# A change to a kernel

A Trainium2 kernel in Tile. Each change is traced through the code before it is run; then its result is given, and at the end why.

## The inputs

From the reference program:

~~~python
D_MODEL = 1024
BATCH = 1
SEQ = 1024
DEPTH = 2
CHUNK = 64
N_A_LAYERS = DEPTH // 2
N_B_LAYERS = DEPTH - N_A_LAYERS
A_HEADS = 8
A_HEAD_K = 128
A_HEAD_V = 128
A_QK_WIDTH = A_HEADS * A_HEAD_K
A_V_WIDTH = A_HEADS * A_HEAD_V
A_CONV = 4
A_CONV_WIDTH = 2 * A_QK_WIDTH + A_V_WIDTH
A_IN_WIDTH = 2 * A_QK_WIDTH + 2 * A_V_WIDTH + 2 * A_HEADS
B_HEADS = 16
B_HEAD_DIM = 64
B_WIDTH = B_HEADS * B_HEAD_DIM
LEFT_CHUNKS = 8
BAND = (LEFT_CHUNKS + 1) * CHUNK
REL_CLIP = 256
FFN_DIM = 2816
FFN_CONV = 3
EPS = 1e-6
NEG_INF = -1e30
kernel_name = "yoco_gdn_chunkattn_convffn"
_drawn_inputs = setup_inputs
def setup_inputs(seed: int = 0) -> dict:
    key = jax.random.key(seed)
    ks = jax.random.split(key, 22)
    def nrm(k, shape, scale):
        return jax.random.normal(k, shape, jnp.float32) * scale
    dt = jnp.exp(jax.random.uniform(ks[5], (N_A_LAYERS, A_HEADS), jnp.float32,
                                    minval=math.log(1e-3), maxval=math.log(1e-1)))
    return {
        "x": nrm(ks[0], (BATCH, SEQ, D_MODEL), 1.0),
        "a_norm": 1.0 + nrm(ks[1], (N_A_LAYERS, D_MODEL), 0.02),
        "a_w_in": nrm(ks[2], (N_A_LAYERS, D_MODEL, A_IN_WIDTH), D_MODEL ** -0.5),
        "a_conv": nrm(ks[3], (N_A_LAYERS, A_CONV, A_CONV_WIDTH), A_CONV ** -0.5),
        "a_A_log": jnp.log(jax.random.uniform(ks[4], (N_A_LAYERS, A_HEADS), jnp.float32, minval=1.0, maxval=16.0)),
        "a_dt_bias": dt + jnp.log(-jnp.expm1(-dt)),
        "a_out_norm": 1.0 + nrm(ks[6], (N_A_LAYERS, A_HEAD_V), 0.02),
        "a_w_out": nrm(ks[7], (N_A_LAYERS, A_V_WIDTH, D_MODEL), A_V_WIDTH ** -0.5),
        "kv_norm": 1.0 + nrm(ks[8], (D_MODEL,), 0.02),
        "w_kv": nrm(ks[9], (D_MODEL, 2 * B_WIDTH), D_MODEL ** -0.5),
        "b_norm": 1.0 + nrm(ks[10], (N_B_LAYERS, D_MODEL), 0.02),
        "b_w_q": nrm(ks[11], (N_B_LAYERS, D_MODEL, B_WIDTH), D_MODEL ** -0.5),
        "b_rel_bias": nrm(ks[12], (N_B_LAYERS, B_HEADS, 2 * REL_CLIP + 1), 0.1),
        "b_w_out": nrm(ks[13], (N_B_LAYERS, B_WIDTH, D_MODEL), B_WIDTH ** -0.5),
        "f_norm": 1.0 + nrm(ks[14], (DEPTH, D_MODEL), 0.02),
        "f_w_up": nrm(ks[15], (DEPTH, D_MODEL, 2 * FFN_DIM), D_MODEL ** -0.5),
        "f_conv": nrm(ks[16], (DEPTH, FFN_CONV, 2 * FFN_DIM), FFN_CONV ** -0.5),
        "f_conv_b": nrm(ks[17], (DEPTH, 2 * FFN_DIM), 0.01),
        "f_w_down": nrm(ks[18], (DEPTH, FFN_DIM, D_MODEL), FFN_DIM ** -0.5),
        "final_norm": 1.0 + nrm(ks[19], (D_MODEL,), 0.02),
    }
def setup_inputs(seed=0):
    import zlib
    import numpy as np
    out = dict(_drawn_inputs(seed))
    spreads = {}
    factors = {'a_out_norm': 4.458,
     'kv_norm': 8.0,
     'b_norm': 8.0,
     'b_rel_bias': 7.741,
     'f_norm': 2.961,
     'f_conv_b': 6.054,
     'final_norm': 2.838}
    for name, (base, spread) in spreads.items():
        noise = np.random.default_rng([zlib.crc32(name.encode()), seed]).standard_normal(out[name].shape)
        drawn = base * np.exp(spread * noise) if base else spread * noise
        out[name] = __import__('jax').numpy.asarray(drawn.astype(out[name].dtype))
    for name, factor in factors.items():
        out[name] = (out[name] * factor).astype(out[name].dtype)
    return out
~~~

## The kernel

This version passes the check below. Parts that the changes do not touch are left out, as marked.

~~~python
from collections import deque
from contextlib import ExitStack
import concourse.bass as bass
import concourse.tile as tile
from concourse import mybir
from concourse.masks import make_identity
from concourse._compat import with_exitstack
F32 = mybir.dt.float32
F32R = mybir.dt.float32r
I32 = mybir.dt.int32
AF = mybir.ActivationFunctionType
ALU = mybir.AluOpType
AX = mybir.AxisListType
P = 128
SEQ = 1024
KT = 8
HALF = 512
NH_A = 8
NH_B = 16
FP = 22
# ... lines 21 to 38 left out
):
    nc = tc.nc
    SB = dict(reuse_waits="tile")
    PS = dict(space=bass.MemoryType.PSUM, reuse_waits="tile")
    const = ctx.enter_context(tc.tile_pool(name="const", bufs=1))
    actp = ctx.enter_context(tc.tile_pool(name="actp", bufs=1))
# ... lines 45 to 69 left out
    epst = const.tile([P, 1], F32, name="epst")
# ... lines 71 to 79 left out
    def split_w(raw, shape, fold=None, on_act=False):
        n = 4 if fold is not None and not on_act else 1
        cut = [slice(i * shape[1] // n, (i + 1) * shape[1] // n) for i in range(n)]
# ... lines 83 to 89 left out
        hi = wp.tile(shape, F32R, name="whi", tag="whi")
        lo = wp.tile(shape, F32R, name="wlo", tag="wlo")
# ... lines 92 to 95 left out
    def load_w(src, c0, k0=0, nk=KT, w=P, fold=None, on_act=False):
        shape = [P, nk, w]
        raw = wp.tile(shape, F32, name="wraw", tag="wraw", bufs=2)
        nc.sync.dma_start(out=raw, in_=src[k0 * P : (k0 + nk) * P, c0 : c0 + w].rearrange("(k p) m -> p k m", p=P))
        return split_w(raw, shape, fold, on_act)
    def dense(ps, wt, wcol, rh, rl, ks, s, first=True, last=True):
        hi, lo = wt
# ... lines 103 to 109 left out
    def hs(s):
        return slice(s * HALF, (s + 1) * HALF)
# ... lines 112 to 174 left out
    def dense_gen(load, post):
        wt = load()
        for s in range(2):
            ps = pacc.tile([P, HALF], F32, name="acc", tag="acc", bufs=3)
            for i in range(KT):
                dense(ps, wt, 0, xh, xl, FULL[i : i + 1], s, first=i == 0, last=i == KT - 1)
                yield
            post(s, ps)
    def split_act(dst, src, s, k):
        nc.scalar.copy(dst[0][k][s], src)
        (nc.vector if k % 2 == 0 else nc.gpsimd).tensor_tensor(dst[1][k][s], src, dst[0][k][s].bitcast(F32), op=ALU.subtract)
    rsn = const.tile([P, 2, 8], F32, name="rsn")
    def sum_in_acts(s):
        return actp.tile([P, HALF], F32, name="nacc", tag=f"xl5_{s}")
    env = {"acc": sum_in_acts}
# ... lines 190 to 201 stand in the diff
        rs = rsn[:, s]
        nc.scalar.activation(rs, pss[:, 0:8], AF.Sqrt, scale=1.0 / SEQ, bias=epst)
# ... lines 204 to 220 stand in the diff
        def start():
            act_tiles((0, 1), acts)
            wv.mark("acts")
            for s in range(2):
                for k in range(soon):
                    early(k, s)
            return
            yield
        def go_on():
            begin()
            for k in range(soon, n):
# ... lines 232 to 234 left out
            yield
        def sums(jobs):
            jobs = [(wt, s, h[m][:, hs(s)], alloc(), m) for wt, m, s in jobs]
            begun = False
            for wt, s, hm, ps, m in jobs:
                begun = residual(m, s, hm, ps)
                if begun:
                    yield
            for i in range(n):
                for wt, s, hm, ps, m in jobs:
                    dense(ps, wt, 0, *acts, ks[i : i + 1], s, first=i == 0 and not begun, last=i == n - 1)
                    yield
            for wt, s, hm, ps, m in jobs:
                if begun:
                    nc.vector.tensor_copy(hm, ps)
                else:
                    nc.vector.tensor_tensor(hm, ps, hm, op=ALU.add)
        def first_parts():
            a, b = [load_w(w, m * P, nk=n) for m in range(2)]
            yield from sums([(a, 0, 0), (a, 0, 1), (b, 1, 0)])
            yield from sums([(b, 1, 1)])
        def part(m, halves):
            wt = load_w(w, m * P, nk=n)
            for s in halves:
                yield from sums([(wt, m, s)])
        def rest(s):
            w_ = 1024 // (KT - n)
            it = norm_steps(h, s, g, normed, keep=True)
            for c in range(KT - n):
                wt = load_w(w, c * w_, k0=n, nk=KT - n, w=w_)
                for m in range(c * w_ // P, (c + 1) * w_ // P):
                    ps = alloc()
                    dense(ps, wt, m * P - c * w_, *acts, [(k - n, k) for k in range(n, KT)], s)
                    yield
                    nc.vector.tensor_tensor(h[m][:, hs(s)], ps, h[m][:, hs(s)], op=ALU.add)
                    nc.sync.dma_start(out=d_r[m][:, hs(s)], in_=h[m][:, hs(s)])
                    next(it)
# ... lines 272 to 274 left out
            def go():
                t0 = wv.now
                next(it)
                yield
                wv.late.append((lambda: True, lambda: t0 + 3, it))
# ... lines 280 to 295 left out
    pacc = main_ps.enter_context(tc.tile_pool(name="pacc", bufs=3, **PS))
    pchain = main_ps.enter_context(tc.tile_pool(name="pchain", bufs=2, **PS))
    paux = main_ps.enter_context(tc.tile_pool(name="paux", bufs=3, **PS))
# ... lines 299 to 302 left out
    with ExitStack() as ph:
        wp = ph.enter_context(tc.tile_pool(name="wp0", bufs=2, **SB))
        dp = ph.enter_context(tc.tile_pool(name="dp", bufs=1, **SB))
# ... lines 306 to 311 left out
        dq = early_dp.enter_context(tc.tile_pool(name="dq", bufs=1, side="right", **SB))
# ... lines 313 to 333 left out
        def project(m, dst, key, need=()):
            dd = []
            def post(s, ps):
                if s == 0:
                    dd.append(dst())
                    dd.append(dp.tile([P, 4], F32, name="halo", tag="halo", bufs=2))
# ... lines 340 to 420 left out
        def invert_blocks(g):
            d_m, d_u = d_ms[g], d_us[g]
            B = dq.tile([64, 32, 32], F32, name="B", tag="B", bufs=1)
            tmp = dq.tile([64, 1024], F32, name="Btmp", tag="Btmp", bufs=1)
            nc.sync.dma_start(out=B, in_=d_m.rearrange("a s c b j i -> (a s c b) j i"))
            nc.gpsimd.memset(B.rearrange("p j i -> p (j i)")[:, 0:1024:33], 1.0)
            def column(i):
                t_ = tmp[:, 0 : i * i].rearrange("p (c j) -> p c j", c=i)
# ... lines 429 to 446 left out
        def merge(hd, s):
# ... lines 448 to 459 left out
            X = dp.tile([P, 4, 32], F32, name="X", tag="X", bufs=1)
# ... lines 461 to 571 left out
        def take_x(i):
            if i % 2 == 0:
                t_ = dp.tile([P, 2, SEQ], F32, name="xt", tag="kq", bufs=4)
                x_tiles.extend(t_[:, j] for j in range(2))
            nc.sync.dma_start(out=x_tiles[i], in_=x[i * P : (i + 1) * P, :])
        def norm_x(i):
            t_ = x_tiles[i]
            jk = dq.tile([P, SEQ], F32, name="xj", tag="vT", bufs=2)
# ... lines 580 to 661 left out
                    ps = pacc.tile([P, HALF], F32, name="acc", tag="acc", bufs=3)
# ... lines 663 to 702 left out
        def after(key, n):
            return lambda: wv.at[key] + n
# ... lines 705 to 723 left out
        ring = []
        def spare():
            if not ring:
                for _ in range(2):
                    t_ = dp.tile([P, 2, SEQ], F32, name="spare", tag="kq", bufs=4)
# ... lines 729 to 732 left out
        env["aux"] = lambda name: paux.tile([P, HALF], F32, name=name, tag="pa")
# ... lines 734 to 753 left out
        with tc.manual_schedule(engines={mybir.EngineType.PE}):
# ... lines 755 to 761 left out
            for _ in range((1, 1, 2, 0)[1]):
                gate_z(next(zs))
# ... lines 764 to 766 left out
            for g in range(4):
                if g < 2:
                    queue_kq(g + 2)
                    queue_v(g + 2)
                    for _ in range((1, 1, 2, 0)[2 + g]):
                        gate_z(next(zs))
                if g == 2:
                    for hd in zs:
                        gate_z(hd)
                    acts, normed, tails = queue_out(
                        a_w_out, h, 6, 6, d_r0, add_x, early_yz, wv.has(("chain", 2, 1)), lambda s: wv.has(("act", 6, s), ("act", 7, s)), g_f[:, 0],
                        lambda: pacc.tile([P, HALF], F32, name="acco", tag="acc", bufs=3),
# ... lines 779 to 783 left out
            for g in range(4):
                for s in range(2):
                    wv.until(wv.has(*[(w, hd, s) for w in ("prep", "merged") for hd in pair(g)]), *((2, 1.0, 0.8) if g + s == 0 else (1.4, 1.2, 1.2)))
                    for c in range(4 * s, 4 * s + 4):
                        its = [step(hd, c, st, *parts[hd, s], Us[hd, s]) for hd in pair(g)]
                        while its:
                            for it in list(its):
                                try:
                                    next(it)
                                except StopIteration:
                                    its.remove(it)
# ... lines 795 to 799 left out
    def two_tiles(wts, tail):
        pss = [[pacc.tile([P, HALF], F32, name="acc", tag="u", bufs=4) for _ in range(2)] for _ in wts]
        for s in range(2):
            for n, (ps, wt) in enumerate(zip(pss, wts)):
                for i in range(KT):
                    dense(ps[s], wt, 0, xh, xl, FULL[i : i + 1], s, first=i == 0, last=i == KT - 1)
                    if (n, i) in ((0, 6), (1, 3)):
                        next(tail, None)
            for _ in tail:
                pass
            yield pss
    def ffn(layer, h, hp, xs, tail, d_r, last):
        w_up, w_dn = f_w_up[layer], f_w_down[layer]
        sub, add = ALU.subtract, ALU.add
        tt = lambda eng, o, a, b, op: eng.tensor_tensor(o, a, b, op=op)
# ... lines 815 to 822 stand in the diff
            jobs.setdefault(max(i, 0), []).append((rank, f))
        def cut(src, ring):
            hi, lo = [wf.tile([P, HALF], F32R, name=ring + x, tag=ring + x, bufs=3 if ring == "u" else 2) for x in "hl"]
            nc.scalar.copy(hi, src)
            tt(nc.gpsimd, lo, src, hi.bitcast(F32), sub)
            return hi, lo
        def triple(ps, w, x, cw, first, last):
            mm(ps, w[0][:, cw], x[0], start=first, stop=False, skip_group_check=True)
            mm(ps, w[0][:, cw], x[1], start=False, stop=False, skip_group_check=True)
            mm(ps, w[1][:, cw], x[0], start=False, stop=last, skip_group_check=True)
        kc = [slice(k * P, (k + 1) * P) for k in range(4)]
        lo4, hi4 = range(4), range(4, 8)
        own = lambda ks, s: [(xs[0][k][s], xs[1][k][s]) for k in ks]
# ... lines 836 to 862 stand in the diff
            k0, m = 4 * (q % 10 - 1), j if q < 20 else FP + j
            nc.sync.dma_start(out=t_, in_=w_up[k0 * P : (k0 + 4) * P, m * P : (m + 1) * P].rearrange("(k p) m -> p k m", p=P))
            raw[j, q] = t_.rearrange("p k m -> p (k m)")
        def operand(j, n):
            a = lambda q: raw[j, q]
            if n == 7:
                tt(nc.vector, a(21), a(11), a(21), sub)
            elif n == 6:
                tt(nc.vector, a(21), a(22), a(21), sub)
            elif n == 5:
                tt(nc.vector, a(11), a(21), a(11), add)
            elif n == 3:
                tt(nc.vector, a(12), a(12), a(21), sub)
            ops[j, n] = cut(a({1: 11, 2: 12, 7: 21, 6: 21, 5: 11, 4: 22, 3: 12}[n]), "u")
        pre, conv_t, hid, keep, bank = {}, {}, {}, {}, {}
# ... lines 878 to 881 left out
        def taps(j, v, step, c0=0, c1=SEQ):
            w, m = cf[:, layer, FP * v + j, :], FP * v + j
            if (j, v) not in conv_t:
                conv_t[j, v] = tp.tile([P, SEQ], F32, name=("gate", "val")[v], tag=("gate", "val")[v])
            t_, p_ = conv_t[j, v], pre[j][v]
            if step == 0:
                nc.scalar.activation(t_[:, c0:c1], p_[:, c0:c1], AF.Identity, scale=w[:, 2:3], bias=cfb[:, layer, m : m + 1])
            else:
                a = max(c0, step)
                nc.vector.scalar_tensor_tensor(t_[:, a:c1], p_[:, a - step : c1 - step], w[:, 2 - step : 3 - step], t_[:, a:c1], op0=ALU.mult, op1=ALU.add)
        def silu(j, c0=0, c1=SEQ):
            nc.scalar.activation(conv_t[j, 0][:, c0:c1], conv_t[j, 0][:, c0:c1], AF.Silu)
        def gated(j, c0=0, c1=SEQ):
            tt(nc.vector, conv_t[j, 1][:, c0:c1], conv_t[j, 1][:, c0:c1], conv_t[j, 0][:, c0:c1], ALU.mult)
        def hidden(j, c0=0, c1=SEQ):
            if j not in hid:
                if j == FP - 1:
                    hid[j] = [fin.tile([P, SEQ], F32R, name=f"hid{i}", tag=f"hid{i}") for i in "hl"]
                else:
                    hid[j] = [hp.tile([P, SEQ], F32R, name=f"hid{i}", tag=f"h{layer + 1}_{2 * (j % 3) + n}") for n, i in enumerate("hl")]
            (hh, hl), v_ = hid[j], conv_t[j, 1]
            nc.scalar.copy(hh[:, c0:c1], v_[:, c0:c1])
            tt(nc.vector, hl[:, c0:c1], v_[:, c0:c1], hh[:, c0:c1].bitcast(F32), sub)
        def product(j, n):
# ... lines 906 to 908 left out
            for k in range(4):
                triple(bank[j, o], ops[j, n], X[n][k], kc[k], o == n and k == 0, k == 3)
        def after(j, n):
            p_ = bank[j, {2: 1, 4: 7, 3: 5}.get(n, n)]
            g_, v_ = new_pre(j)
            if n == 1:
                keep[j] = tp.tile([P, HALF], F32, name="keep", tag="keep", bufs=2)
                nc.scalar.copy(keep[j], p_)
            elif n == 6:
                tt(nc.vector, keep[j], p_, keep[j], add)
                keep[j, 7] = tp.tile([P, HALF], F32, name="keep7", tag="keep7")
                tt(nc.vector, keep[j, 7], bank[j, 7], keep[j], add)
            elif n == 5:
                tt(nc.vector, v_[:, HALF:SEQ], p_, keep[j, 7], add)
            elif n == 2:
                nc.scalar.copy(g_[:, 0:HALF], p_)
            elif n == 4:
                tt(nc.vector, v_[:, 0:HALF], p_, keep[j], add)
            elif n == 3:
                tt(nc.vector, g_[:, HALF:SEQ], p_, keep[j], add)
        pos, dpos = {}, {}
        def step(key, f):
            pos[key] = len(seq)
            seq.append(f)
        ops0 = {}
        first_ps = {}
        def plain(i):
            def f():
# ... lines 937 to 957 stand in the diff
                step((j, s + 1), lambda j=j, n=n: product(j, n))
                i = pos[j, s + 1]
                at(i - 2, lambda j=j, n=n: operand(j, n))
                due[i] = (j, n)
# ... lines 962 to 977 stand in the diff
        for q in (11, 12, 21, 22):
            load(0, q)
        for q in (11, 21, 22):
            load(1, q)
        at(0, lambda: [ops0.__setitem__((r, c), cut(raw[0, 10 * (r + 1) + c + 1], "d" if (r, c) == (1, 1) else "u")) for r, c in ((0, 0), (0, 1), (1, 0), (1, 1))], 0)
# ... lines 983 to 1003 stand in the diff
                lambda: (taps(FP - 1, 0, 2, c0, c1), silu(FP - 1, c0, c1), gated(FP - 1, c0, c1), hidden(FP - 1, c0, c1)),
# ... lines 1005 to 1011 stand in the diff
        at(end, half(0, HALF)[0], 2)
        at(end + 1, half(0, HALF)[1], 2)
# ... lines 1014 to 1027 stand in the diff
                nc.sync.dma_start(out=hr, in_=d_r[u])
            else:
                for c in range(2):
# ... lines 1031 to 1037 stand in the diff
                        x_ = [t_[:, hs(s)] for t_ in hid[2 * g + i]]
                        o = i * 256 + (u % 2) * P
                        triple(ps[:, hs(s)], w_, x_, slice(o, o + P), i == 0, i == 1)
                return
            for t in range(4):
                o_ = ps[:, t * 256 : (t + 1) * 256]
                if g == 0:
                    for c in range(2):
                        nc.tensor.matmul(o_[:, c * P : (c + 1) * P], hrs[g, u][:, c * HALF + t * P : c * HALF + (t + 1) * P], ident, is_transpose=True, start=t % 2 == 0 and c == 0, stop=False, skip_group_check=True)
            for t in range(4):
                o_ = ps[:, t * 256 : (t + 1) * 256]
                tk = slice((4 * (u % 2) + t) * P, (4 * (u % 2) + t + 1) * P)
                for i in range(2):
                    hh, hl = [x_[:, tk] for x_ in hid[2 * g + i]]
                    c = slice(i * 256, (i + 1) * 256)
                    mm(o_, hh, w_[0][:, c], start=i == 0 and g > 0, stop=False, skip_group_check=True)
                    mm(o_, hh, w_[1][:, c], start=False, stop=False, skip_group_check=True)
                    mm(o_, hl, w_[0][:, c], start=False, stop=i == 1, skip_group_check=True)
        def down_sum(g, u):
            hr = hrs[g, u]
            if g == 0 and layer == 1:
                nc.scalar.copy(hr, dps[g, u])
            else:
# ... lines 1061 to 1074 stand in the diff
            t_ = wf.tile([P, nk, w], F32, name="fr", tag=next(raws), bufs=2)
            nc.sync.dma_start(out=t_, in_=w_dn[k0 * P : (k0 + nk) * P, c0 : c0 + w].rearrange("(k p) m -> p k m", p=P))
            fw[key] = t_.rearrange("p k m -> p (k m)")
        k0 = 2 * NG
        fh, fps, norms = {}, {}, []
        n0 = len(seq)
        if layer == 0:
            order = [(0, m) for m in range(KT)] + [(1, m) for m in range(KT)]
            ring = lambda s, m: "d" if s == 0 and m in (3, 4) else "u"
            halves = {}
            def part(s, m, ks):
                def f():
                    if ks[0] == 0:
                        if s == 0 and m in (3, 4):
                            if not halves:
                                halves[0] = pacc.tile([P, SEQ], F32, name="pf", tag="d", bufs=2)
                            fps[s, m] = halves[0][:, hs(m - 3)]
                        else:
                            fps[s, m] = pacc.tile([P, HALF], F32, name="pf", tag="u", bufs=4)
                    for k in ks:
                        triple(fps[s, m], fw[s, m], [t_[:, hs(s)] for t_ in hid[k0 + k]], kc[k], k == 0, k == 3)
                return f
            def closing(s, m):
                def f():
                    tt(nc.vector, fh[m][:, hs(s)], fps[s, m], fh[m][:, hs(s)], add)
                    if m == 0:
                        norms.append(norm_steps(fh, s, None, last))
                    next(norms[s])
                    nc.sync.dma_start(out=d_h[m][:, hs(s)], in_=fh[m][:, hs(s)])
                    if s == 1:
                        for _ in range(1 if m < 2 else 2):
                            next(norms[0], None)
                return f
            for m in range(5):
                step(("f", 0, m, 0), part(0, m, range(3)))
            for m in range(5):
                step(("f", 0, m), part(0, m, range(3, 4)))
            for s, m in order[5:]:
# ... lines 1113 to 1120 stand in the diff
                    fh[m] = fin.tile([P, SEQ], F32, name=f"h{m}", tag=f"h{m}")
# ... lines 1122 to 1139 stand in the diff
                def f():
                    ps = fps[t] = pacc.tile([P, SEQ], F32, name="pf", tag="d", bufs=2)
                    for c in range(2):
                        for k in range(2):
                            hh, hl = [x_[:, t * P : (t + 1) * P] for x_ in hid[k0 + k]]
                            hi, lo = fw[k, c]
                            mm(ps[:, hs(c)], hh, hi, start=k == 0, stop=False)
# ... lines 1147 to 1165 stand in the diff
                for _, f in sorted(jobs.pop(i, ()), key=lambda j_: j_[0]):
                    f()
                if i < len(seq):
                    seq[i]()
        assert not jobs
        left.close()
        return right, norms[1] if norms else None
    main_ps.close()
    main_ps = ctx.enter_context(ExitStack())
    pacc = main_ps.enter_context(tc.tile_pool(name="pacc1", bufs=1, **PS))
    env["aux"] = lambda name: pacc.tile([P, SEQ], F32, name=name, tag="d", bufs=2)
    d_h = [dram.tile([P, SEQ], F32, name=f"d_h{k}") for k in range(KT)]
    xb = ([[None, None] for _ in range(KT)], [[None, None] for _ in range(KT)])
    ctx_f, tail0 = ffn(0, h, hp, normed, tails[0], d_r0, xb)
    ctx_o = ctx.enter_context(ExitStack())
    wp = ctx_o.enter_context(tc.tile_pool(name="wp1", bufs=2, **SB))
    xh, xl = xb
    first = two_tiles([load_w(w_kv, 0, fold=g_kv, on_act=True), load_w(b_w_q, 0, fold=g_b, on_act=True)], tail0)
    next(first)
    ctx_f.close()
    ctx_h.close()
    d_o = [dram.tile([P, SEQ], F32, name=f"d_o{k}") for k in range(KT)]
    with ExitStack() as ph:
        odd = ctx_o.enter_context(tc.tile_pool(name="bp1", bufs=1, **SB))
        bp = ph.enter_context(tc.tile_pool(name="bp", bufs=1, **SB))
        early_bp = ExitStack()
        even = early_bp.enter_context(tc.tile_pool(name="bp0", bufs=1, side="right", **SB))
# ... lines 1193 to 1200 left out
        def queue_kv(p):
            own = [(slice(64 * a, 64 * a + 64), slice(64 - 64 * a, 128 - 64 * a)) for a in range(2)]
            kv = kvs[p] = {}
            def post_k(s, ps):
                if s == 0:
                    kv["k"] = [(odd if p % 2 else even).tile([P, SEQ], F32R, name="kA", tag="kA", bufs=2) for _ in range(2)]
                c, kA = hs(s), kv["k"]
                for a, (r, r2) in enumerate(own):
                    nc.scalar.copy(kA[a][r, c], ps[r])
                    nc.vector.tensor_tensor(kA[a][r2, c], ps[r], kA[a][r, c].bitcast(F32), op=ALU.subtract)
            def post_q(s, ps):
                if s == 0:
                    kv["q"] = [(odd if p % 2 else even).tile([P, SEQ], F32R, name="qA", tag="qA", bufs=2) for _ in range(2)]
                    kv["ql"] = q_low(p % 2)
                c, qA, qL = hs(s), kv["q"], kv["ql"]
                for a, (r, r2) in enumerate(own):
                    nc.scalar.activation(qA[a][r, c], ps[r], AF.Copy, scale=0.125)
# ... lines 1218 to 1221 left out
            def turn(s, vt):
# ... lines 1223 to 1225 left out
                for a in range(2):
                    vs = kv["v"][a][:, 4 * s : 4 * s + 4, :]
                    src = pv[:, :, 64 * a : 64 * a + 64]
# ... lines 1229 to 1248 left out
        def bias_tile(hd):
            b = bp.tile([P, 640], F32, name="bt", tag="bt", bufs=3)
            src = bass.AP(b_bias.tensor, b_bias.offset + hd * 767, [[1, P], [1, 640]])
# ... lines 1252 to 1255 left out
        def scores(a, t, kA, qA, qL, bt):
# ... lines 1257 to 1261 left out
            k0 = (t - nk + 1) * P
# ... lines 1263 to 1275 left out
        def attend(a, tp, kv, sc, oT, more, tail):
# ... lines 1277 to 1324 left out
            for b0 in range(0, len(blocks), 2):
                bl = blocks[b0 : b0 + 2]
                p_ = turn(bl)
# ... lines 1328 to 1331 left out
                tail = lambda b0=b0, bl=bl, p_=p_: apply(b0, bl, *p_)
            last = tail
            def end():
# ... lines 1335 to 1337 left out
        def units():
            for p in range(8):
                oT = (odd if p % 2 else even).tile([P, SEQ], F32, name="oT", tag="oT", bufs=1)
                bts = [bias_tile(2 * p)]
                for a, tp in [(i % 2, i // 2) if p == 7 else (i // 4, i % 4) for i in range(8)]:
                    if a == len(bts):
                        bts.append(bias_tile(2 * p + 1))
                    yield p, a, tp, oT, bts[a]
        def score_steps(u, sc):
            p, a, tp, _, bt = u
# ... lines 1348 to 1355 left out
        env["aux"] = lambda name: pB.tile([P, HALF], F32, name=name, tag="pt", bufs=2)
# ... lines 1357 to 1371 left out
        def last_act(oT, s):
# ... lines 1373 to 1375 left out
            yield
        wv = Weave()
        queue_kv(0)
        main_ps.close()
        pB = ph.enter_context(tc.tile_pool(name="pB", bufs=1, **PS))
        pacc = ph.enter_context(tc.tile_pool(name="paccB", bufs=1, **PS))
        with tc.manual_schedule(engines={mybir.EngineType.PE}):
            for p in range(1, 8):
                queue_kv(p)
            acts, normed, tails = queue_out(
                b_w_out, h, 7, 6, d_r1, add_h, early_o, wv.has(("o", 5)), lambda s: wv.has(("act", s)), g_f[:, 1],
                lambda: pacc.tile([P, HALF], F32, name="acco", tag="acc", bufs=3),
                begin, wv.has(("o", 6)), 4, 3)
            ahead = deque()
            us = units()
            def look():
                u = next(us, None)
                if u is not None:
                    sc = []
                    ahead.append((u, sc))
                    return score_steps(u, sc)
                return iter(())
            for _ in range(2):
                for _ in look():
                    wv.fill(2)
            tail = None
            while ahead:
                (p, a, tp, oT, _), sc = ahead.popleft()
# ... lines 1404 to 1406 left out
                def more():
                    i = next(hook)
                    if i < 6 and (1, 0, 1, 0, 0, 0)[i]:
                        next(steps, None)
                    wv.fill((1.8, 1, 2, 1.7, 2.2, 1)[min(i, 5)])
                tail = attend(a, tp, kvs[p], sc, oT, more, tail)
                def close(tail=tail, p=p, a=a, tp=tp, oT=oT):
                    tail()
                    if p == 7 and a == 1 and tp % 2 == 1:
                        wv.late.append((wv.has("acts"), lambda: 0, last_act(oT, tp // 2)))
                    if p < 7 and (a, tp) == (1, 3):
                        nc.sync.dma_start(out=d_o[p], in_=oT)
                        wv.mark(("o", p))
                tail = close
                for _ in steps:
                    more()
            tail()
            wv.until(lambda: not (wv.dense or wv.short or wv.late), 3)
    ctx_o.close()
    pacc = ctx.enter_context(tc.tile_pool(name="pacc2", bufs=1, **PS))
# ... lines 1427 to 1442 stand in the diff
def _lay(i):
    import numpy as np
    def colv(a, n):
        return np.asarray(a).reshape(n, P).T
    c = [
        np.asarray(i["a_conv"])[0].reshape(4, 24, P).transpose(2, 1, 0).reshape(P, -1),
        np.asarray(i["f_conv"]).reshape(2, 3, 44, P).transpose(3, 0, 2, 1).reshape(P, -1),
        np.asarray(i["f_conv_b"]).reshape(2, 44, P).transpose(2, 0, 1).reshape(P, -1),
        colv(i["a_norm"], 8),
        colv(i["f_norm"], 16),
# ... lines 1453 to 1459 left out
    bias = np.pad(rb, ((0, 0), (0, 639 - 256)), mode="edge")[:, 256 - 127 :]
    d = {
# ... lines 1462 to 1469 left out
        "b_bias": bias,
# ... lines 1471 to 1474 left out
def kernel(**inputs):
# ... lines 1476 to 1483 left out
    for name, a in laid.items():
        arrays[f"in_{name}_dram"] = a
        args.append(nc.dram_tensor(f"in_{name}_dram", a.shape, _mybir.dt.from_np(a.dtype), kind="ExternalInput").ap())
# ... lines 1487 to 1491 left out
~~~

## The check

Each version is built for the chip and then run in the instruction-level simulator with its race detector on. The run must end, and the outputs must be finite and agree with the reference within bounds. A version can fail by a data race, a semaphore race, a deadlock, NaN or inf, wrong values, a read of memory that it has not written, or a refusal by the build. The simulator fills memory that was never written with NaN and refuses most reads of bytes that still belong to an earlier tile. Tile gives a tile its slot at its first write; tiles of one tag take their slots in the order in which the code first writes them, while other ready work may be reordered; a deadlock over slots is found when the kernel is built.

## Change 1, to the kernel above

~~~diff
--- before.py
+++ after.py
@@ -190,12 +190,15 @@
     hp = wp = None
     def norm_steps(h, s, g, dst, keep=False):
         acc = env["acc"](s)
+        before = None
         for k in range(KT):
             sq = acc if k == 0 else env["tmp"]()
             nc.scalar.activation(sq, h[k][:, hs(s)], AF.Square)
-            if k > 0:
-                nc.vector.tensor_tensor(acc, acc, sq, op=ALU.add)
-            yield
+            if before is not None:
+                nc.vector.tensor_tensor(acc, acc, before, op=ALU.add)
+            before = sq if k > 0 else None
+            yield
+        nc.vector.tensor_tensor(acc, acc, before, op=ALU.add)
         pss = env["aux"]("pss")
         for t in range(4):
             mm(pss[:, 2 * t : 2 * t + 2], acc[:, t * P : (t + 1) * P], ones[:, 0:2], start=True, stop=True)
@@ -204,17 +207,25 @@
         nc.vector.reciprocal(rs, rs)
         yield
         act_tiles((s,), dst)
+        def low(t_, k):
+            eng = (nc.gpsimd if k < 4 else nc.vector) if keep and s == 1 else (nc.vector if k % 2 == 0 else nc.gpsimd)
+            eng.tensor_tensor(dst[1][k][s], t_, dst[0][k][s].bitcast(F32), op=ALU.subtract)
         psb = env["aux"]("psb")
         for t in range(4):
             mm(psb[:, t * P : (t + 1) * P], rs[:, 2 * t : 2 * t + 1].broadcast_to([P, P]), ident, start=True, stop=True)
+        before = None
         for k in range(KT):
             t_ = h[k][:, hs(s)] if keep else env["tmp"]()
             if g is None:
                 nc.vector.tensor_tensor(t_, psb[:, 0:HALF], h[k][:, hs(s)], op=ALU.mult)
             else:
                 nc.vector.scalar_tensor_tensor(t_, h[k][:, hs(s)], g[:, k : k + 1], psb[:, 0:HALF], op0=ALU.mult, op1=ALU.mult)
-            split_act(dst, t_, s, k)
-            yield
+            nc.scalar.copy(dst[0][k][s], t_)
+            if before is not None:
+                low(*before)
+            before = t_, k
+            yield
+        low(*before)
     wv = None
     def queue_out(w, h, n, soon, d_r, residual, early, start_need, late_need, g, alloc, begin, begin_need, both, delay):
         ks = FULL[:n]
@@ -815,8 +826,9 @@
         d_hu = [dram.tile([P, SEQ], F32, name=f"d_hu{layer}_{u}") for u in range(KT)]
         left, right = ExitStack(), ExitStack()
         tp = left.enter_context(tc.tile_pool(name=f"ft{layer}", bufs=1, **SB))
-        wf = left.enter_context(tc.tile_pool(name=f"fw{layer}", bufs=1, **SB))
-        xt = right.enter_context(tc.tile_pool(name=f"xt{layer}", bufs=1, side="right", **SB))
+        wf = right.enter_context(tc.tile_pool(name=f"fw{layer}", bufs=1, side="right", **SB))
+        ctx_x = ExitStack()
+        xt = ctx_x.enter_context(tc.tile_pool(name=f"xt{layer}", bufs=1, **SB))
         NG = 9 if layer == 0 else 10
         seq, jobs = [], {}
         def at(i, f, rank=1):
@@ -836,27 +848,38 @@
         more = lambda n: [tuple(xt.tile([P, HALF], F32R, name=f"x{n}{i}{k}", tag=f"x{n}{i}{k}") for i in "hl") for k in range(4)]
         X = {1: own(lo4, 0), 2: own(hi4, 0)}
         b = lambda k, s: h[k][:, hs(s)]
-        def split(n, k, src):
-            d = X[n][k]
-            nc.scalar.copy(d[0], src)
-            tt(nc.vector if k % 2 else nc.gpsimd, d[1], src, d[0].bitcast(F32), sub)
-        def sums32():
+        def high(n, k, src):
+            nc.scalar.copy(X[n][k][0], src)
+        def low(n, k, src, eng):
+            tt(eng, X[n][k][1], src, X[n][k][0].bitcast(F32), sub)
+        def sums3():
             for k in range(4):
                 tt(nc.vector, b(k, 1), b(4 + k, 1), b(k, 1), sub)
+        def sums2():
+            for k in range(4):
                 tt(nc.vector, b(k, 0), b(k, 1), b(k, 0), add)
-                split(6, k, b(k, 0))
-        def sums3():
+                high(6, k, b(k, 0))
+        def lows2():
             for k in range(4):
-                X[7].append(tuple(actp.tile([P, HALF], F32R, name=f"x7{i}{k}", tag=f"x{i}{k}_1") for i in "hl"))
-                split(7, k, b(k, 1))
-        def sums41():
+                low(6, k, b(k, 0), nc.vector)
+        def parts3():
+            X[7] = [tuple(actp.tile([P, HALF], F32R, name=f"x7{i}{k}", tag=f"x{i}{k}_1") for i in "hl") for k in range(4)]
+            for k in range(4):
+                high(7, k, b(k, 1))
+            for k in range(4):
+                low(7, k, b(k, 1), nc.vector if k % 2 else nc.gpsimd)
+        def sums1():
+            for k in range(4):
+                tt(nc.vector, b(4 + k, 1), b(4 + k, 1), b(k, 0), sub)
+                high(5, k, b(4 + k, 1))
+            for k in range(4):
+                low(5, k, b(4 + k, 1), nc.vector)
+        def sums4():
             for k in range(4):
                 tt(nc.vector, b(4 + k, 0), b(4 + k, 0), b(k, 0), sub)
-                tt(nc.vector, b(k, 0), b(4 + k, 1), b(k, 0), sub)
-                split(5, k, b(k, 0))
-        def sums4():
+                high(4, k, b(4 + k, 0))
             for k in range(4):
-                split(4, k, b(4 + k, 0))
+                low(4, k, b(4 + k, 0), nc.gpsimd if k % 2 else nc.vector)
         raw, ops = {}, {}
         def load(j, q):
             t_ = wf.tile([P, 4, P], F32, name=f"r{q}", tag=f"r{q}", bufs=1 if q == 12 else 2)
@@ -937,21 +960,20 @@
                 s, r, c = ((0, 0, 0), (0, 0, 1), (0, 1, 0), (0, 1, 1), (1, 0, 0), (1, 1, 0), (1, 0, 1), (1, 1, 1))[i]
                 if c == 0:
                     first_ps[s, r] = pacc.tile([P, HALF], F32, name="pu0", tag="u", bufs=4)
-                if i == 3:
-                    next(tail)
                 if i == 4:
-                    for _ in tail:
-                        pass
-                    X[7], X[3] = [], own(hi4, 1)
+                    X[3] = own(hi4, 1)
                 x_ = own((lo4, hi4)[c], s)
                 for k in range(4):
                     triple(first_ps[s, r], ops0[r, c], x_[k], kc[k], c == 0 and k == 0, c == 1 and k == 3)
-                    if i == 1 and k == 2:
+                    if (i, k) == (0, 3):
                         next(tail)
+                    if (i, k) == (1, 1):
+                        for _ in tail:
+                            pass
             return f
         for i in range(8):
             step((0, i), plain(i))
-        spread = lambda n, lo: [lo + (i * n) // 8 for i in range(8)]
+        units = lambda g: (0, 2, 4, 6, 1, 3, 5, 7) if g == 9 else range(KT)
         due = {}
         for j in range(1, FP):
             for s, n in enumerate((1, 7, 2, 6, 5, 4, 3) if j == 1 else (1, 7, 6, 5, 2, 4, 3)):
@@ -962,16 +984,16 @@
                 t_ = 7 * j + s
                 for g in range(NG):
                     t0 = 7 * (2 * g + 2) + 6
-                    offs = [0, 2, 3, 5, 6, 8, 9, 11] if g < 9 else [1, 3, 5]
-                    for u, o in enumerate(offs):
+                    offs = [0, 2, 3, 5, 6, 8, 9, 11] if g < 9 else [0, 2, 3, 5, 6]
+                    for u, o in zip(units(g), offs):
                         if t_ == t0 + o and j < FP:
                             step(("d", g, u), lambda g=g, u=u: down(g, u))
         for g in range(NG):
-            for u in range(KT):
+            for u in units(g):
                 if ("d", g, u) not in pos:
                     step(("d", g, u), lambda g=g, u=u: down(g, u))
         for i, (j, n) in due.items():
-            at(i + 1, lambda j=j, n=n: after(j, n), 0)
+            at(i + 1 if (j, n) != (1, 2) else i + 4, lambda j=j, n=n: after(j, n), 0)
         end = pos[FP - 1, 7]
         def nx(j, s):
             return pos[j + 1, s] if j + 1 < FP else end + s
@@ -983,21 +1005,23 @@
         for i, (s, r) in ((2, (0, 0)), (4, (0, 1)), (7, (1, 0)), (8, (1, 1))):
             at(i, lambda s=s, r=r: nc.scalar.copy(new_pre(0)[r][:, hs(s)], first_ps[s, r]), 0)
         X[6], X[5], X[4] = more("t2"), more("t1"), more("t4")
-        at(5, sums32, 0)
-        at(6, sums3, 0)
-        at(7, sums41, 0)
+        at(2, sums3, 1)
+        at(3, sums2, 1)
+        at(4, lows2, 1)
+        at(6, parts3, 2)
+        at(7, sums1, 2)
         at(8, sums4, 2)
         at(5, lambda: load(1, 12), 3)
         for j in range(1, FP - 1):
             for q, s in ((21, 2), (11, 3), (22, 4), (12, 7)):
                 at(pos[j, s], lambda j=j, q=q: load(j + 1, q), 3)
         for j in range(FP - 1):
-            at(pos[j, 7] if j else 9, lambda j=j: (taps(j, 1, 0), taps(j, 1, 1)), 2)
-            at(nx(j, 1) if j else 9, lambda j=j: (taps(j, 1, 2), taps(j, 0, 0)), 2)
-            at(nx(j, 2) if j else 10, lambda j=j: taps(j, 0, 1), 2)
-            at(nx(j, 3) if j else 11, lambda j=j: (taps(j, 0, 2), silu(j)), 2)
-            at(nx(j, 4), lambda j=j: gated(j), 2)
-            at(nx(j, 5), lambda j=j: hidden(j), 2)
+            at(pos[j, 7] if j else 10, lambda j=j: (taps(j, 1, 0), taps(j, 1, 1)), 2)
+            at(nx(j, 1) if j else 11, lambda j=j: (taps(j, 1, 2), taps(j, 0, 0)), 2)
+            at(nx(j, 2) if j else 11, lambda j=j: taps(j, 0, 1), 2)
+            at(nx(j, 3) if j else 12, lambda j=j: (taps(j, 0, 2), silu(j)), 2)
+            at(nx(j, 4) if j else 13, lambda j=j: gated(j), 2)
+            at(nx(j, 5) if j else 13, lambda j=j: hidden(j), 2)
         def half(c0, c1):
             return (
                 lambda: (taps(FP - 1, 1, 0, c0, c1), taps(FP - 1, 1, 1, c0, c1), taps(FP - 1, 1, 2, c0, c1), taps(FP - 1, 0, 0, c0, c1), taps(FP - 1, 0, 1, c0, c1)),
@@ -1005,7 +1029,7 @@
             )
         def open_fin():
             nonlocal fin
-            right.close()
+            ctx_x.close()
             fin = right.enter_context(tc.tile_pool(name=f"fin{layer}", bufs=1, side="right", **SB))
         fin = None
         at(end + 1, open_fin, 0)
@@ -1014,14 +1038,17 @@
         at(end + 2, lambda: (half(HALF, SEQ)[0](), half(HALF, SEQ)[1]()), 2)
         dops, hrs, dps, draw = {}, {}, {}, {}
         turns = iter(range(999))
-        def new_hr():
+        def new_hr(held):
+            if held:
+                return fin.tile([P, SEQ], F32, name="hr", tag="hr", bufs=3)
             return hp.tile([P, SEQ], F32, name="hr", tag=f"h{layer + 1}_{6 + next(turns) % 2}")
-        def load_dn(g, p_):
+        def load_dn(g, u):
+            p_ = u // 2
             t_ = wf.tile([P, 2, 256], F32, name="dr", tag="dr", bufs=2)
             nc.sync.dma_start(out=t_, in_=w_dn[2 * g * P : (2 * g + 2) * P, p_ * 256 : (p_ + 1) * 256].rearrange("(k p) m -> p k m", p=P))
-            draw[g, p_] = t_.rearrange("p k m -> p (k m)")
+            draw[g, u] = t_.rearrange("p k m -> p (k m)")
         def load_h(g, u):
-            hr = hrs[g, u] = new_hr()
+            hr = hrs[g, u] = new_hr(g == 9 and u in (3, 5, 7))
             if g > 0:
                 nc.sync.dma_start(out=hr, in_=d_hu[u])
             elif layer == 0:
@@ -1031,7 +1058,7 @@
                     nc.sync.dma_start(out=hr[:, hs(c)], in_=d_r[u // 2 * 2 + c][:, hs(u % 2)])
         def down(g, u):
             ps = dps[g, u] = pacc.tile([P, SEQ], F32, name="pd", tag="d", bufs=2)
-            w_ = dops[g, u // 2]
+            w_ = dops[g, u]
             if layer == 0:
                 for s in range(2):
                     for i in range(2):
@@ -1061,14 +1088,18 @@
                 tt(nc.vector, hr, dps[g, u], hr, add)
             nc.sync.dma_start(out=d_hu[u], in_=hr)
         for g in range(NG):
-            for u in range(KT):
+            prev = None
+            for u in units(g):
                 i = pos["d", g, u]
-                if u % 2 == 0:
-                    at(i - 5, lambda g=g, u=u: load_dn(g, u // 2), 3)
-                    at(i - 2, lambda g=g, u=u: dops.__setitem__((g, u // 2), cut(draw[g, u // 2], "d")), 1)
-                prev = pos["d", g, u - 1] + 1 if u else i - 3
-                at(prev, lambda g=g, u=u: load_h(g, u), 4)
+                if prev is None or prev // 2 != u // 2:
+                    at(i - 5, lambda g=g, u=u: load_dn(g, u), 3)
+                    at(i - 1 if g == 9 else i - 2, lambda g=g, u=u: dops.__setitem__((g, u), cut(draw[g, u], "d")), -1 if g == 9 else 1)
+                else:
+                    at(i, lambda g=g, u=u, prev=prev: dops.__setitem__((g, u), dops[g, prev]), 1)
+                t_ = pos["d", g, prev] + 1 if prev is not None else i - 3
+                at(end + 1 if g == 9 and u in (3, 5, 7) else t_, lambda g=g, u=u: load_h(g, u), 4)
                 at(i + 1, lambda g=g, u=u: down_sum(g, u), 0)
+                prev = u
         raws = iter([f"r{q}" for q in (11, 21, 22)] * 99)
         fw = {}
         def load_last(key, k0, nk, c0, w):
@@ -1113,8 +1144,8 @@
                 step(("f", s, m), part(s, m, range(4)))
             for n, (s, m) in enumerate(order):
                 i = pos.get(("f", s, m, 0), pos["f", s, m])
-                at(n0 - 3 + n if n < 5 else i - 5, lambda s=s, m=m: load_last((s, m, "r"), k0, 4, m * P, P), 3)
-                at(i - 2, lambda s=s, m=m: fw.__setitem__((s, m), cut(fw[s, m, "r"], ring(s, m))))
+                at((n0 - 4, n0 - 3, n0 - 2, n0 - 5, n0 - 5)[n] if n < 5 else i - 5, lambda s=s, m=m: load_last((s, m, "r"), k0, 4, m * P, P), 3)
+                at(end - 1 if ring(s, m) == "d" else i - 2, lambda s=s, m=m: fw.__setitem__((s, m), cut(fw[s, m, "r"], ring(s, m))), -1)
                 at(pos["f", s, m] + 1, closing(s, m), 0)
             def fin_h():
                 for m in range(KT):
@@ -1122,18 +1153,18 @@
                 for s in range(2):
                     for m in range(KT):
                         nc.sync.dma_start(out=fh[m][:, hs(s)], in_=d_hu[m][:, hs(s)])
-                env["tmp"] = lambda: fin.tile([P, HALF], F32, name="nt", tag="nt", bufs=3)
+                env["tmp"] = lambda: fin.tile([P, HALF], F32, name="nt", tag="nt", bufs=2)
                 env["acc"] = lambda s: fin.tile([P, HALF], F32, name="nacc", tag="nacc")
                 env["aux"] = lambda name: pacc.tile([P, SEQ], F32, name=name, tag="d", bufs=2)
             at(end + 1, fin_h, 3)
         else:
             def prep_last(k, c):
-                hi, lo = [fin.tile([P, HALF], F32R, name=f"f{x}", tag=f"f{x}{k}{c}") for x in "hl"]
+                hi, lo = [actp.tile([P, HALF], F32R, name=f"f{x}{k}{c}", tag=f"x{x}{2 * k + c}_0") for x in "hl"]
                 nc.scalar.copy(hi, fw[k, c])
                 tt(nc.gpsimd, lo, fw[k, c], hi.bitcast(F32), sub)
                 fw[k, c] = hi, lo
             def load_t(t):
-                fh[t] = fin.tile([P, SEQ], F32, name="ht", tag="ht", bufs=3)
+                fh[t] = fin.tile([P, SEQ], F32, name="ht", tag="ht", bufs=4)
                 for p_ in range(4):
                     nc.sync.dma_start(out=fh[t][:, p_ * 256 : (p_ + 1) * 256], in_=d_hu[2 * p_ + t // 4][:, t % 4 * 256 : (t % 4 + 1) * 256])
             def tile_of(t):
@@ -1147,19 +1178,26 @@
                             mm(ps[:, hs(c)], hh, lo, start=False, stop=False)
                             mm(ps[:, hs(c)], hl, hi, start=False, stop=k == 1)
                 return f
+            its = {}
             def closing(t):
                 def f():
                     for c in range(2):
                         tt(nc.vector, fh[t][:, hs(c)], fps[t][:, hs(c)], fh[t][:, hs(c)], add)
-                    last(t, fh[t], fin)
+                    its[t] = last(t, fh[t], fin)
+                    next(its[t])
+                    if t > 0:
+                        next(its[t - 1], None)
+                    if t == KT - 1:
+                        next(its[t], None)
                 return f
             for t in range(KT):
                 step(("f", t), tile_of(t))
             for n, (k, c) in enumerate(((0, 0), (1, 0), (0, 1), (1, 1))):
-                at(end - 1 + n, lambda k=k, c=c: load_last((k, c), k0 + k, 1, c * HALF, HALF), 3)
-                at(end + 3 + n // 2, lambda k=k, c=c: prep_last(k, c))
+                at(end - 2 + n, lambda k=k, c=c: load_last((k, c), k0 + k, 1, c * HALF, HALF), 3)
+                at(end + 1 + n, lambda k=k, c=c: prep_last(k, c), -1)
+            at(end + 1, lambda: last(None, None, fin), 3)
             for t in range(KT):
-                at(pos["f", t] - 2 if t > 1 else n0 - 1, lambda t=t: load_t(t), 4)
+                at(max(pos["f", t] - 3, n0) if t > 3 else n0 - 2, lambda t=t: load_t(t), 4)
                 at(pos["f", t] + 1, closing(t), 0)
         with tc.manual_schedule():
             for i in range(len(seq) + 8):
@@ -1427,16 +1465,20 @@
     env["aux"] = lambda name: pacc.tile([P, SEQ], F32, name=name, tag="d", bufs=2)
     g_fin = []
     def norm_out(t, ht, fin):
-        if not g_fin:
+        if t is None:
             g_fin.append(fin.tile([P, SEQ], F32, name="g_fin", tag="g_fin"))
             nc.sync.dma_start(out=g_fin[0], in_=rows[:, 16:].broadcast_to([P, SEQ]))
-        ss = fin.tile([P, 2], F32, name="ss", tag="ss", bufs=2)
-        nc.scalar.activation(fin.tile([P, SEQ], F32, name="jk", tag="jk"), ht, AF.Square, accum_out=ss[:, 0:1])
-        nc.scalar.activation(ss[:, 1:2], ss[:, 0:1], AF.Sqrt, scale=1.0 / SEQ, bias=epst)
-        nc.vector.reciprocal(ss[:, 1:2], ss[:, 1:2])
-        for i in range(2):
-            nc.vector.scalar_tensor_tensor(ht[:, hs(i)], ht[:, hs(i)], ss[:, 1:2], g_fin[0][:, hs(i)], op0=ALU.mult, op1=ALU.mult)
-            nc.sync.dma_start(out=out[t * P : (t + 1) * P, hs(i)], in_=ht[:, hs(i)])
+            return
+        def go():
+            ss = fin.tile([P, 2], F32, name="ss", tag="ss", bufs=3)
+            nc.scalar.activation(fin.tile([P, SEQ], F32, name="jk", tag="jk"), ht, AF.Square, accum_out=ss[:, 0:1])
+            nc.scalar.activation(ss[:, 1:2], ss[:, 0:1], AF.Sqrt, scale=1.0 / SEQ, bias=epst)
+            yield
+            nc.vector.reciprocal(ss[:, 1:2], ss[:, 1:2])
+            for i in range(2):
+                nc.vector.scalar_tensor_tensor(ht[:, hs(i)], ht[:, hs(i)], ss[:, 1:2], g_fin[0][:, hs(i)], op0=ALU.mult, op1=ALU.mult)
+                nc.sync.dma_start(out=out[t * P : (t + 1) * P, hs(i)], in_=ht[:, hs(i)])
+        return go()
     ctx_f, _ = ffn(1, h, hp, normed, tails[0], d_r1, norm_out)
     ctx_f.close()
     ctx_h.close()
~~~

### Trace

**Step 1. The diff, in order.**
- `norm_steps`: each square's add is deferred one step and a final add follows the loop. The low-half subtraction is also deferred one step, through `low` and `before`. Engines change for `keep and s == 1`.
- `ffn` pools: `wf` moves to the right side, and `xt` moves to the left in `ctx_x`.
- Sums: `sums32/3/41/4` become `sums3, sums2, lows2, parts3, sums1, sums4`.
- `plain`: the tail is drained in steps 0 and 1.
- Group 9 takes units in order 0,2,4,6,1,3,5,7, and `after(1,2)` moves to i+4.
- Job times, `new_hr`, `load_dn` and `dops` keys change per unit.
- Last-stage loads move. Tag `nt` goes from 3 to 2 slots, `ht` from 3 to 4, and the `prep_last` tiles go into `actp`.
- `norm_out` becomes a generator, with its second half run one step later.

**Step 2. Sums.** Are the operands still the same algebra? `sums3` sets b(k,1)=B22−B12. `sums2` sets b(k,0)=that+B11=T2. `sums1` sets b(4+k,1)=B22−T2, where the old code put the same value into b(k,0). `sums4` sets b(4+k,0)=B21−T2, with b(k,0) still T2. All four agree with the old values. X[3] is `own(hi4, 1)`, the split tiles, so overwriting h does not harm it.

**Step 3. Tail before sums.** `sums3` reads b(·,1) at job 2. The tail starts with 8 `next` calls spent in `rest`, so it is suspended after the eighth square. The `(0, 3)` call does the final add, `pss` and the reciprocal; the `(1, 1)` loop drains the rest, including the closing `low(*before)`. Jobs of i=2 run after seq[1], so b(·,1) is normalized. Step i=4 reads `own(lo4, 1)` after that.

**Step 4. X[7] slots.** `parts3` writes tags `x{i}{k}_1` at job 6. The split tiles of lo4, s=1 are read in plain steps 4, (1,0,0), and 5, (1,1,0). Steps 6 and 7 read hi4. The tags are therefore free, and product(1,7) at position 9 finds X[7] ready. X[6] is ready by job 4 for position 11, X[5] by 7 for 12, X[4] by 8 for 13.

**Step 5. `after(1,2)` late.** Product n=2 is at position 10, so the copy runs at job 14. Bank `u` has 4 slots. The j=2 first product is step 15, emitted after that copy. `taps(1,0,0)` also comes after the copy. No overwrite.

**Step 6. Group 9.** Relative to t0's product at 0, the units land at 1,4,6,9,11, then `end`=12, then 13,14,15. Loads (i−5) fall at −4,−1,1,4,6,8,9,10 and cuts (i−1) at 0,3,5,8,10,12,13,14. Tag `dr` has two slots. Load seven, at 9, needs the cut of unit 1 at 10, which is on ScalarE and GpSimd. That cut needs the load issued at 6, not load seven, so SP waits across engines without a cycle. Units 3,5,7 take `hr` from `fin` at `end + 1`, rank 4, after `open_fin` at rank 0.

**Step 7. `load_t` data.** Tiles t=0..3 read `d_hu[2 * p_ + 0]`, units 0,2,4,6, all written before `n0 - 2`, where n0 = end+4. Tiles t≥4 read odd units, and unit 7's store is in `down_sum` at n0, rank 0, before rank 4. Data order holds.

**Step 8. Tag `prep_last`.** It reuses `xh0_0`..`xl3_0`, which is X[1]. The last read of X[1] is product(21,1), well before `end + 1`. Closed.

**Step 9. Tag `nt`, two slots, layer 0.** How many are live? In `closing(1, m)` two generators interleave: `next(norms[1])`, then `next(norms[0], None)` once for m<2 and twice after. `norms[0]` has used 8 steps by then.
- m=0: `norms[1]` squares into `nacc`. `norms[0]` does its final add, `pss` and reciprocal.
- m=1: `norms[1]` writes sq1 (slot A) and holds it in `before`. `norms[0]` writes t0 (slot B, since g is None and keep is False), copies it, and holds it.
- m=2: `norms[1]` writes sq2 on ScalarE. It needs A, which the VectorE add of sq1 frees; that add is emitted just after and does not need sq2, so it can proceed. Then `norms[0]` writes t1: `nc.vector.tensor_tensor(t_, psb[:, 0:HALF], h[k][:, hs(s)], op=ALU.mult)`.

At that write, A holds sq2, whose reader is the VectorE add at m=3. B holds t0, whose last reader is `low(*before)` with k=0, `nc.vector` by `k % 2 == 0`, emitted after t1's write and copy. Both releases sit behind t1 in VectorE's own order, and t1 waits for one of them. If the written order binds VectorE, nothing behind t1 can run. The old code added sq in its own step and subtracted t in its own step, and it had three slots.

**Step 10. May the order bend?** The job loop is under `with tc.manual_schedule():` with no engine list, whereas other places write `engines={mybir.EngineType.PE}`. This reads as the written order on every engine. If the scheduler could still move `low` ahead of t1, the cycle would dissolve, because `low(t0)` depends only on t0 and its copy. The body of that construct is not printed.

**Step 11. Tag `ht`, four slots, layer 1.** `load_t(4)` runs at max(n0+4−3, n0)=n0+1, rank 4. Slots hold t=0..3. `closing(0)` at n0+1 runs only `go`'s first half. The store `nc.sync.dma_start(out=out[...], in_=ht...)` of tile 0 comes from `next(its[t - 1], None)` in `closing(1)` at n0+2. So an SP load waits for a store that stands later on the same SP queue. This is the same shape as step 9, one step short. The old version stored at n0+1, rank 0, ahead of the load.

**Step 12. Remaining places.** `ss` with 3 slots covers two open generators. `ctx_x` closes before `left`, so the left stack unwinds in order. GpSimd `low` touches SBUF only. `nacc` has one slot: the second square waits on `pss` matmuls emitted later, but on PE, without a cycle.

**Step 13. Weighing.** Values, data order and tile reads hold wherever traced. Two slot cycles stand: `nt` in layer 0 is met first, `ht` in layer 1 second. Each is certain if the written order binds the engine. The doubt is only whether the schedule may reorder around a blocked first write. The forecast is a deadlock over slots found while the kernel is built.

Verdict before the run: it deadlocks (chance of passing: 27 in 100).

### Result

The version deadlocked.

~~~text
DeadlockException: Deadlock detected!
Tile nt_12559 (needed by I-12560, InstTensorTensor from kernel.py::220) is waiting for a slot of tag 'nt' (without tag= or offset=, a tile's tag is its name) of pool 'fin0' (bufs=2); all of that tag's slots are held by nt_12532, nt_12555.
Tile wraw_13256 (needed by I-13257, InstDMACopy from kernel.py::99) is waiting for a slot of tag 'wraw' (without tag= or offset=, a tile's tag is its name) of pool 'wp1' (bufs=2); all of that tag's slots are held by wraw_12942, wraw_13051.
Tile whi_12952 (needed by I-12954, InstTensorCopy from kernel.py::92) is waiting for a slot of tag 'whi' (without tag= or offset=, a tile's tag is its name) of pool 'wp1' (bufs=2); all of that tag's slots are held by whi_12701, whi_12715.
If the tiles on a line above must be live at the same time, raise bufs= for their tag or give some of them another tag.
  line 1530, in kernel: with _tile.TileContext(nc) as tc:
~~~

## Trying a fix

Step 9 found it: `nt_12559` is the multiply at line 220, and `nt_12532` and `nt_12555` are the two held tiles. A repair must emit `low` before the next `env["tmp"]()` first write, needing no extra space. Step 11's `ht` load must follow the store that frees it.

~~~diff
--- before.py
+++ after.py
@@ -216,4 +216,7 @@
         before = None
         for k in range(KT):
+            if before is not None and not keep:
+                low(*before)
+                before = None
             t_ = h[k][:, hs(s)] if keep else env["tmp"]()
             if g is None:
@@ -1198,5 +1201,5 @@
             at(end + 1, lambda: last(None, None, fin), 3)
             for t in range(KT):
-                at(max(pos["f", t] - 3, n0) if t > 3 else n0 - 2, lambda t=t: load_t(t), 4)
+                at(pos["f", t] - 2 if t > 3 else n0 - 2, lambda t=t: load_t(t), 4)
                 at(pos["f", t] + 1, closing(t), 0)
         with tc.manual_schedule():
~~~

With `low` emitted first, each multiply finds the earlier product's slot released, and each square waits only for an add ahead of that multiply, so two slots suffice. `load_t(4)` now follows `closing(1)`, which stores tile 0. Pool sizes stay as the change set them. The waits on `wraw` and `whi` are likely consequences; a separate cycle or space shortage in unprinted lines or in layer 1 remains the main risk. Chance of passing: 76 in 100.

The patched version passed the check.

The pass shows that both patched places hold together; neither hunk was run alone, and the patched version was not run on a chip. The patch cures the `nt` cycle that the message reports, and takes away the `ht` cycle that step 11 infers from the code. It gives up, where `keep` is false, the deferral of `low` past the next multiply; the deferral across the `yield` stays. "A repair must emit `low`" is too strong: a third `nt` slot would also break that cycle, though its space was not tested.

## Why change 1 failed

The deciding rule is that under `with tc.manual_schedule():` with no engine list the written order binds every engine: a first write that waits for a slot cannot be passed by a release behind it on the same engine. Before the change, each square and each product had its last reader written in its own step, and `nt` had three slots. For `ht`, the store of tile 0 stood ahead of the load that took its slot.

On a chip. The build stops while the instructions are being ordered, so no program exists and nothing reaches a chip.

The trace in hindsight. The forecast was right, and step 9 decided it. Step 10's doubt is settled: the written order does bind. Step 3 partly rests on left-out lines of `queue_out`, and step 8 on the tags that `act_tiles` uses. Step 11's second cycle was never run: the build stopped in layer 0, and the patched version moves `load_t(4)` to n0+2, rank 4, after the rank-0 store in `closing(1)`.

To carry over. When a change delays a tile's last reader past a later first write of the same tag on the same in-order engine, count the tiles live at that write, from every piece of code that shares the tag, against `bufs`.
